# A change to a kernel

A Trainium2 kernel in Tile. Each change is traced through the code before it is run; then its result is given, and at the end why.

## The inputs

From the reference program:

~~~python
D_MODEL = 1024
BATCH = 1
SEQ = 512
DEPTH = 2
HEAD_DIM = 64
SB_HEADS = 4
MLA_HEADS = 4
RWKV_HEADS = 8
SB_WIDTH = SB_HEADS * HEAD_DIM
MLA_WIDTH = MLA_HEADS * HEAD_DIM
RWKV_WIDTH = RWKV_HEADS * HEAD_DIM
MIX_WIDTH = SB_WIDTH + MLA_WIDTH + RWKV_WIDTH
MLA_Q_LORA = 192
MLA_KV_LORA = 128
MLA_NOPE_DIM = 64
MLA_ROPE_DIM = 32
MLA_V_DIM = HEAD_DIM
ROPE_THETA = 10000.0
RWKV_DECAY_LORA = 64
RWKV_AAA_LORA = 64
RWKV_GATE_LORA = 128
RWKV_GN_EPS = 64e-5
SB_COLS = 3 * SB_WIDTH
MLA_COLS = MLA_Q_LORA + MLA_KV_LORA + MLA_ROPE_DIM
RWKV_COLS = 3 * RWKV_WIDTH + RWKV_DECAY_LORA + RWKV_AAA_LORA + RWKV_GATE_LORA
IN_COLS = SB_COLS + MLA_COLS + RWKV_COLS
D_FF = 2816
CONV_WIDTH = 3
Q_BLOCK = 128
LN_EPS = 1e-5
RMS_EPS = 1e-6
DEEPNORM_ALPHA = (2 * DEPTH) ** 0.25
DEEPNORM_BETA = (8 * DEPTH) ** -0.25
N_MIXERS = 2
N_LAYERS_A = (DEPTH + N_MIXERS - 1) // N_MIXERS
N_LAYERS_B = DEPTH // N_MIXERS
LRU_WIDTH = D_MODEL
LRU_HEADS = 4
CONV_WIDTH_2 = 4
LRU_C = 8.0
def setup_inputs(seed=0):
    out = dict(first_inputs(seed))
    for name, value in second_inputs(seed + 1).items():
        if name != "x":
            out[name + "_2"] = value
    return out
def setup_inputs(seed=0):
    import zlib
    import numpy as np
    out = dict(_drawn_inputs(seed))
    spreads = {}
    factors = {'mla_q_norm': 8.0,
     'mla_kv_norm': 8.0,
     'rwkv_w2': 8.0,
     'rwkv_a0': 7.211,
     'rwkv_k_k': 5.611,
     'rwkv_k_a': 4.78,
     'rwkv_gn_g': 8.0,
     'rwkv_gn_b': 8.0,
     'ffn_conv_b': 8.0,
     'norm_mix_g_2': 3.414,
     'lru_b_y_2': 8.0,
     'lru_b_in_2': 5.911,
     'lru_conv_b_2': 5.516,
     'lru_b_a_2': 8.0,
     'lru_b_x_2': 8.0,
     'lru_b_out_2': 22.199,
     'norm_ffn_g_2': 3.641,
     'pool_scale_2': 4.137}
    for name, (base, spread) in spreads.items():
        noise = np.random.default_rng([zlib.crc32(name.encode()), seed]).standard_normal(out[name].shape)
        drawn = base * np.exp(spread * noise) if base else spread * noise
        out[name] = __import__('jax').numpy.asarray(drawn.astype(out[name].dtype))
    for name, factor in factors.items():
        out[name] = (out[name] * factor).astype(out[name].dtype)
    return out
~~~

## The kernel

This version passes the check below. Parts that the changes do not touch are left out, as marked.

~~~python
import math
from contextlib import ExitStack
import numpy as np
import concourse.bass as bass
import concourse.tile as tile
from concourse import mybir
F32 = mybir.dt.float32
F32R = mybir.dt.float32r
AF = mybir.ActivationFunctionType
ALU = mybir.AluOpType
AX = mybir.AxisListType
P = 128
S = 512
D = 1024
NK = D // P
DFF = 2816
NF1 = DFF // P
DFF2 = 4096
NF2 = DFF2 // P
# ... lines 20 to 26 stand in the diff
    if _PCOLS:
        return _PCOLS
    at = 0
    def add(name, n):
        nonlocal at
        _PCOLS[name] = (at, n)
        at += n
    for l in range(DEPTH):
        for n, c in (("mu", 14), ("w0", 4), ("a0", 4), ("kk", 4), ("ka", 4), ("rk", 4), ("gng", 4), ("gnb", 4),
# ... lines 36 to 43 left out
    _PCOLS["_total"] = (at, 0)
    return _PCOLS
def _blk(w):
    k, m = w.shape
    return np.ascontiguousarray(w.reshape(k // P, P, m // P, P).transpose(2, 1, 0, 3))
def _cols(v):
    return np.asarray(v).reshape(-1, P).T
def host_layout(i):
# ... lines 52 to 54 left out
    o["xT"] = np.ascontiguousarray(i["x"][0].T.reshape(NK, P, S))
# ... lines 56 to 61 left out
    wins, winv, smalls = [], [], []
    for l in range(DEPTH):
        mu = i["rwkv_mu"][l]
        r_, k_, v_, lo_, gd_ = mu[:512], mu[512:1024], mu[1024:1536], mu[1536:1664], mu[1664:1792]
        put(f"mu{l}", np.concatenate([_cols(lo_), _cols(gd_), _cols(r_), _cols(k_), _cols(v_)], 1))
        for n, s in (("w0", "rwkv_w0"), ("a0", "rwkv_a0"), ("kk", "rwkv_k_k"), ("ka", "rwkv_k_a"),
# ... lines 68 to 70 left out
        put(f"rk{l}", _cols(i["rwkv_r_k"][l].reshape(-1)))
        put(f"cw{l}", np.concatenate([_cols(i["ffn_conv_w"][l][t]) for t in range(3)], 1))
# ... lines 73 to 77 left out
        put(f"nfg{l}", _cols(i["norm_ffn_g_2"][l]))
        w = i["w_in"][l]
        sb, mla, rw = w[:, :768], w[:, 768:1120], w[:, 1120:]
        kr = mla[:, 320:352]
        krs = np.concatenate([kr[:, 16:], kr[:, :16]], 1)
        cols = [rw[:, 1536:1664], rw[:, 1664:1792]]
# ... lines 84 to 94 stand in the diff
        ukv = i["mla_w_ukv"][l].reshape(128, 4, 128)
        uq2 = np.zeros((P, 512), f)
        uq2[:64] = uq[128:]
        smalls.append(np.concatenate([
            np.concatenate([i["rwkv_w2"][l], i["rwkv_a2"][l]], 0), i["rwkv_g2"][l], uq[:128], uq2,
            ukv[:, :, :64].reshape(128, 256), ukv[:, :, 64:].reshape(128, 256)], 1))
    o["w_in"] = np.stack(wins)
    o["w_inv"] = np.stack(winv)
# ... lines 103 to 105 left out
    for l in range(DEPTH):
        b = _blk(i["ffn_w_up"][l])
        up.append(np.stack([b[:NF1], b[NF1:]], 1))
# ... lines 109 to 114 left out
    def bd(w):
        return w.reshape(4, 2, P, 256).transpose(0, 2, 1, 3)
    o["l_wax"] = np.ascontiguousarray(np.stack([bd(i["lru_w_a_2"][0]), bd(i["lru_w_x_2"][0])], 2))
    o["p_w"] = np.ascontiguousarray(bd(i["pool_w_2"][0]).reshape(2, 2, P, 2, 256).transpose(0, 2, 1, 3, 4))
# ... lines 119 to 122 left out
    put("cw2", np.concatenate([_cols(i["lru_conv_w_2"][0][t]) for t in range(4)], 1))
    put("cb2", _cols(i["lru_conv_b_2"][0]))
    put("ba", _cols(i["lru_b_a_2"][0].reshape(-1)))
    put("bx", _cols(i["lru_b_x_2"][0].reshape(-1)))
# ... lines 127 to 135 left out
    strict = (s64[:, None] < t64[None]).astype(f)
    incl = (s64[:, None] <= t64[None]).astype(f)
    ident = np.eye(P, dtype=f)
    i2 = (s64[:, None] == t64[None]).astype(f)
    kq = (p[:, None] < p[None]).astype(f)
    sel = np.zeros((P, 2), f)
    sel[:64, 0] = 1
    sel[64:, 1] = 1
    bd64 = sel @ sel.T
    selk = np.zeros((P, P), f)
    for r in range(32):
# ... lines 147 to 155 stand in the diff
    for n, a in parts:
        _CON[n] = (at, a.shape[1])
        at += a.shape[1]
    o["con"] = np.concatenate([a for _, a in parts], 1).astype(f)
    inv = 1.0 / (10000.0 ** (np.arange(0, 32, 2, dtype=f) / 32))
    ang = np.arange(S, dtype=f)[None] * inv.astype(f)[:, None]
    rope = np.zeros((P, S), f)
# ... lines 163 to 166 left out
    rst = np.ones((P, S), f)
    rst[:, ::64] = 0
    cnt = np.arange(1, S + 1, dtype=f)
    rc = [np.broadcast_to((1.0 / np.minimum(cnt, f(w))).astype(f), (P, S)) for w in (2, 4, 8, 16)]
    o["con2"] = np.concatenate([rope, rst] + rc, 1).astype(f)
    return o
_CON = {}
_NAMES = ["xT", "prm", "con", "con2", "w_in", "w_inv", "small", "w_o", "w_up", "w_dn", "w_mod", "l_wy",
          "l_win", "l_wout", "l_wax", "p_w", "f_w1", "f_w2"]
class K:
    def __init__(self, ctx, tc, a, out, dbg=None):
        self.tc, self.nc, self.a, self.out, self.dbg = tc, tc.nc, a, out, dbg or {}
        ep = ctx.enter_context
        self.cp = ep(tc.tile_pool(name="cp", bufs=1))
        self.xp = ep(tc.tile_pool(name="xp", bufs=1))
        self.wp = ep(tc.tile_pool(name="wp", bufs=1))
        self.dp = ep(tc.tile_pool(name="dp", bufs=1, space=bass.MemoryType.DRAM))
        self.n = 0
    def nm(self, s):
        self.n += 1
        return f"{s}_{self.n}"
    def slot(self, name="t", shape=(P, S), dt=F32, tag=None, bufs=None):
        pool, dtag, dbufs = self.phase
        if tag == "xh":
            pool, bufs = self.xp, 16
        elif tag is None:
            tag, bufs = dtag, dbufs
        else:
            bufs = bufs or self.tags[tag]
        return pool.tile(list(shape), dt, tag=tag, name=self.nm(name), bufs=bufs)
    def slotr(self, name="r", tag=None):
        return self.slot(name, dt=F32R, tag=tag)
    def ps(self, name="ps", shape=(P, S), tag="ps"):
        bufs = self.pst[tag]
        return self.psp.tile(list(shape), F32, tag=tag, name=self.nm(name), bufs=bufs)
    def tiny(self, w, name="ty"):
        return self.cp.tile([P, w], F32, tag=f"ty{w}", name=self.nm(name), bufs=12)
# ... lines 204 to 214 left out
    def wload(self, src, kk, cols):
        nc = self.nc
        raw = self.wp.tile([P, kk, cols], F32, tag="raw", name=self.nm("raw"), bufs=3)
        nc.sync.dma_start(raw, src)
        hi = self.wp.tile([P, kk, cols], F32R, tag="whi", name=self.nm("whi"), bufs=2)
        lo = self.wp.tile([P, kk, cols], F32R, tag="wlo", name=self.nm("wlo"), bufs=2)
        nc.scalar.activation(hi, raw, AF.Copy)
        nc.vector.tensor_tensor(lo, raw, hi.bitcast(F32), op=ALU.subtract)
        return hi, lo
    def mm3(self, out, w, k, x, start, stop, cols=slice(0, P)):
        hi, lo = w
        xh, xl = x
        nc = self.nc
        nc.tensor.matmul(out, hi[:, k, cols], xh, start=start, stop=False)
        nc.tensor.matmul(out, hi[:, k, cols], xl, start=False, stop=False)
        nc.tensor.matmul(out, lo[:, k, cols], xh, start=False, stop=stop)
    def split(self, t, tag=None):
        nc = self.nc
        hi, lo = self.slotr("xh", tag), self.slotr("xl", tag)
        nc.scalar.activation(hi, t, AF.Copy)
        nc.vector.tensor_tensor(lo, t, hi.bitcast(F32), op=ALU.subtract)
        return hi, lo
    def gemm(self, src, xs):
        ps = self.ps("g")
        nk = len(xs)
        for k0 in range(0, nk, 8):
            kn = min(8, nk - k0)
            w = self.wload(src[:, k0:k0 + kn], kn, P)
# ... lines 243 to 251 left out
    def con(self, name):
        a, n = _CON[name]
        return self.con_t[:, a:a + n]
    def setup(self):
        nc, cp, a = self.nc, self.cp, self.a
        self.prm_t = cp.tile([P, _pcols()["_total"][0]], F32, name="prm_t")
        nc.scalar.dma_start(self.prm_t, a["prm"])
        self.con_t = cp.tile([P, a["con"].shape[1]], F32, name="con_t")
        nc.scalar.dma_start(self.con_t, a["con"])
        self.ident = self.con("ident")
        def mkr(nm_, src):
# ... lines 263 to 272 stand in the diff
        self.omu = cp.tile([P, 28], F32, name="omu")
        self.kap = cp.tile([P, 8], F32, name="kap")
        for l in range(DEPTH):
            nc.vector.tensor_scalar(self.omu[:, 14 * l:14 * l + 14], self.prms(f"mu{l}"), -1.0, 1.0,
                                    op0=ALU.mult, op1=ALU.add)
            nc.vector.tensor_scalar(self.kap[:, 4 * l:4 * l + 4], self.prms(f"ka{l}"), -1.0, 1.0,
                                    op0=ALU.mult, op1=ALU.add)
        self.rope = cp.tile([P, S], F32, name="rope")
        nc.scalar.dma_start(self.rope, a["con2"][:, 0:S])
        self.rst = cp.tile([P, S], F32, name="rst")
        nc.scalar.dma_start(self.rst, a["con2"][:, S:2 * S])
        self.xhl = []
        for k in range(NK):
            t = self.slot("x")
            nc.scalar.dma_start(t, a["xT"][k])
            self.xhl.append(self.split(t, "xh"))
        self.xd = a["xT"]
    def stats_begin(self):
        self.s1 = self.s2 = None
    def stats_add(self, y, mean=True):
        nc = self.nc
        sq = self.slot("sq")
        nc.scalar.activation(sq, y, AF.Square)
        if self.s2 is None:
            self.s1, self.s2 = y, sq
        else:
            n2 = self.slot("s2")
            nc.vector.tensor_tensor(n2, self.s2, sq, op=ALU.add)
# ... lines 301 to 305 left out
    def rows(self, stat, n, tag="ps"):
        ps = self.ps("row", tag=tag)
        for b in range(4):
            self.nc.tensor.matmul(ps[:, b * P:(b + 1) * P], stat[:, b:b + 1].to_broadcast([P, P]), self.ident,
                                  start=True, stop=True)
        return ps
    def stats_end(self, width, eps, mean=True):
        nc = self.nc
        ps = self.ps("st")
        for b in range(4):
            bs = slice(b * P, (b + 1) * P)
# ... lines 317 to 334 left out
        nm = self.tiny(4)
# ... lines 336 to 341 left out
    def layer_norm(self, ys, g, b, keep=False):
        nc = self.nc
        ra, rb = self.stats_end(float(D), 1e-5)
        x, hl = [], []
        xd = self.dp.tile([NK, P, S], F32, tag="xd", name=self.nm("xd"), bufs=2)
        for k in range(NK):
# ... lines 348 to 350 left out
            nc.vector.tensor_tensor(t2, t, rb, op=ALU.add)
            xk = self.slot("x")
            nc.scalar.activation(xk, t2, AF.Identity, scale=self.prm(g, k), bias=self.prm(b, k))
            if keep:
                x.append(xk)
            else:
                nc.scalar.dma_start(xd[k], xk)
                hl.append(self.split(xk, "xh"))
        self.x, self.xhl, self.xd = x, hl, xd
    def rms_mod(self, gcol, scol):
        nc = self.nc
        ra, _ = self.stats_end(float(D), 1e-6, mean=False)
        hl, hs = [], []
        for k in range(NK):
# ... lines 365 to 367 left out
            nc.scalar.activation(h, t, AF.Identity, scale=gcol(k), bias=scol(k))
            hs.append(h)
        return hs
    def modulation(self, i):
        nc = self.nc
        if i == 0:
            cs = self.cp.tile([P, 8], F32, name="cond_s")
            nc.scalar.activation(cs, self.prms("c"), AF.Sigmoid)
            self.cond = self.cp.tile([P, 8], F32, name="cond")
            nc.vector.tensor_tensor(self.cond, cs, self.prms("c"), op=ALU.mult)
        ps = self.ps("mod")
# ... lines 379 to 385 stand in the diff
                    nc.vector.tensor_scalar(n, raw, self.cond[:, k:k + 1], None, op0=ALU.mult)
                else:
                    nc.vector.scalar_tensor_tensor(n, raw, self.cond[:, k:k + 1], acc, op0=ALU.mult, op1=ALU.add)
                acc = n
# ... lines 390 to 402 stand in the diff
        nc.scalar.activation(t, ps, AF.Identity, scale=self.omu[:, 14 * l + j:14 * l + j + 1])
        nc.vector.scalar_tensor_tensor(t[:, 1:], ps[:, 0:S - 1], self.prm(f"mu{l}", j), t[:, 1:],
                                       op0=ALU.mult, op1=ALU.add)
        return t
    def pre_tile(self, n, shape=(P, S), bufs=1):
        return self.slot(n, shape, tag="p_" + n, bufs=bufs)
    def rwkv_pre(self, l, hp, r, k, v, st):
        nc = self.nc
        V, A, G, T = nc.vector, nc.scalar, nc.gpsimd, nc.tensor
        pt_ = self.pre_tile
        wt = self.slot("wt", (P, 2, P), tag="wt", bufs=2)
        nc.sync.dma_start(wt[:, 0], self.a["small"][l, :, hp * P:(hp + 1) * P])
        nc.sync.dma_start(wt[:, 1], self.a["small"][l, :, S + hp * P:S + (hp + 1) * P])
        pw = self.ps("pw", tag="rw")
        T.matmul(pw, wt[0:64, 0], st["wd"][0:64, :], start=True, stop=True)
        cs = pt_("cs")
        A.activation(cs, pw, AF.Sigmoid, bias=self.prm(f"w0{l}", hp))
        pa = self.ps("pa", tag="rw")
        T.matmul(pa, wt[64:128, 0], st["wd"][64:128, :], start=True, stop=True)
        a = pt_("a")
        A.activation(a, pa, AF.Sigmoid, bias=self.prm(f"a0{l}", hp))
        V.tensor_tensor_scan(cs, self.rst, cs, 0.0, op0=ALU.mult, op1=ALU.add)
        pt = pt_("P")
        A.activation(pt, cs, AF.Exp, scale=-CDEC)
        pi = pt_("Pi")
        A.activation(pi, cs, AF.Exp, scale=CDEC)
        km = pt_("km")
        V.tensor_scalar(km, a, self.prm(f"ka{l}", hp), self.kap[:, 4 * l + hp:4 * l + hp + 1], op0=ALU.mult,
                        op1=ALU.add)
        V.tensor_tensor(km, km, k, op=ALU.mult)
        kraw = k
        V.tensor_scalar(kraw, k, self.prm(f"kk{l}", hp), None, op0=ALU.mult)
        sq = pt_("sq")
        A.activation(sq, kraw, AF.Square)
        pss = self.ps("pss", tag="rw")
        for b in range(4):
            T.matmul(pss[:, 2 * b:2 * b + 2], sq[:, b * P:(b + 1) * P], self.con("sel"), start=True, stop=True)
# ... lines 440 to 457 left out
        be = a
        V.tensor_tensor(be, a, kraw, op=ALU.mult)
        V.tensor_tensor(be, be, pi, op=ALU.mult)
        beh = pt_("beh")
        V.tensor_tensor(c3(beh), c3(be), pc, op=ALU.mult)
        ka = pi
        V.tensor_tensor(ka, km, pi, op=ALU.mult)
        kah = km
        V.tensor_tensor(c3(kah), c3(ka), pc, op=ALU.mult)
        R = [self.slot("R", (P, 4, 2, 64), tag="grp") for _ in range(2)]
        al = pt_("al")
        for h in range(2):
            A.activation(c3(al)[:, h:8:2], ar[h][:, :, 0, :], AF.Copy)
        def tr(src):
            ps = self.ps("tr", (P, 4, 2, 64), tag="rw")
            for b in range(4):
                T.transpose(ps[:, b].rearrange("p j t -> p (j t)"), src[:, b * P:(b + 1) * P], self.ident)
            return ps
        pal = tr(al)
        for j in range(2):
            A.activation(R[j][:, :, 0, :], pal[:, :, j, :], AF.Copy)
        pbe = tr(beh)
        nb = self.slot("nb", (P, 4, 2, 64), tag="grp")
        V.tensor_tensor(nb, pbe, nq.unsqueeze(3).to_broadcast([P, 4, 2, 64]), op=ALU.mult)
        pka = tr(kah)
        kt = pt_("kt", (P, 4, 2, 64))
        A.activation(kt, pka, AF.Copy)
        pv = tr(v)
        vt = pt_("vt", (P, 4, 2, 64))
        A.activation(vt, pv, AF.Copy)
        bv = self.slot("bv", tag="grp")
        V.tensor_tensor(bv, v, pb, op=ALU.mult)
        AD = [self.slot("AD", (P, 2, 4, 64), tag="grp") for _ in range(2)]
        Bm, Em = pt_("B", (P, 2, 4, 64)), pt_("E", (P, 2, 4, 64))
        for j in range(2):
            rows = slice(64 * j, 64 * j + 64)
            pad = self.ps("pad", (P, 4, 2, 64), tag="rw")
            pbe2 = self.ps("pbe2", (P, 4, 2, 64), tag="rw")
            for c in range(8):
                o = slice(64 * (c % 2), 64 * (c % 2) + 64)
                rhs = ar[c % 2][rows, c // 2].rearrange("p q t -> p (q t)")
                T.matmul(pad[o, c // 2].rearrange("p q t -> p (q t)"), be[rows, c * 64:c * 64 + 64], rhs,
# ... lines 500 to 510 stand in the diff
        pvv = [self.ps("pvv", (P, 4, 2, 64), tag="rw") for _ in range(2)]
        for j in range(2):
            q = slice(64 * j, 64 * j + 64)
            for c in range(8):
                o = slice(64 * (c % 2), 64 * (c % 2) + 64)
                T.matmul(pbv[o, j, c // 2], Bm[o, j, c // 2], vt[o, c // 2, j, :], start=True, stop=True)
                T.matmul(pvv[c % 2][q, c // 2, 0], vt[o, c // 2, j, :], Em[o, j, c // 2], start=True, stop=True)
                T.matmul(pvv[c % 2][q, c // 2, 1], kt[o, c // 2, j, :], vt[o, c // 2, j, :], start=True, stop=True)
        for j in range(2):
            A.activation(R[j][:, :, 1, :], pbv[:, j], AF.Copy)
        EV, N0 = self.slot("EV", (P, 8, 64), tag="grp"), self.slot("N0", (P, 8, 64), tag="grp")
        for h in range(2):
            A.activation(EV[:, h:8:2], pvv[h][:, :, 0], AF.Copy)
            A.activation(N0[:, h:8:2], pvv[h][:, :, 1], AF.Copy)
        return dict(ar=ar, nb=nb, AD=AD, R=R, bv=bv, pc=pcs, EV=EV, N0=N0, wt=wt)
    def rwkv_inverse(self, sts):
        nc = self.nc
        V = nc.vector
        nu = 8 * len(sts)
        np_ = 4 * nu
        d1 = self.dp.tile([nu, 4, 32, 32], F32, tag="d1", name=self.nm("d1"), bufs=2)
        d2 = self.dp.tile([nu, 4, 32, 32], F32, tag="d2", name=self.nm("d2"), bufs=2)
# ... lines 533 to 539 left out
        x = self.slot("xinv", (P, 1024), tag="big", bufs=2)
        nc.sync.dma_start(x[0:np_], d1.rearrange("u i s t -> (u i) (s t)"))
        tmp = self.slot("tinv", (P, 1024), tag="big", bufs=2)
# ... lines 543 to 545 left out
        for j in range(1, 31):
            n = 31 - j
            sh = [np_, j, n]
# ... lines 549 to 553 left out
    def rwkv_join(self, s, d2, n):
        nc = self.nc
        V, A, T = nc.vector, nc.scalar, nc.tensor
# ... lines 557 to 589 left out
    def rwkv_post(self, l, hp, s, tts, st):
        nc = self.nc
        V, A, T, G = nc.vector, nc.scalar, nc.tensor, nc.gpsimd
        X = s["R"]
# ... lines 594 to 598 left out
        qt = lambda n: self.slot(n, (P, 8, 64), tag="q_" + n, bufs=1)
# ... lines 600 to 602 left out
        for h in range(2):
            o = slice(64 * h, 64 * h + 64)
            c = slice(h, 8, 2)
            pr = self.ps("pr", (P, 4, 2, 64), tag="rw")
# ... lines 607 to 619 left out
        for c in range(1, 7):
            pz = self.ps("pz", (P, 64), tag="rw")
# ... lines 622 to 625 left out
            V.tensor_tensor(Z[:, c], pz, N[:, c], op=ALU.add)
        py = self.ps("py", (P, 8, 64), tag="rw")
        for c in range(1, 8):
            for j in range(2):
                q = slice(64 * j, 64 * j + 64)
# ... lines 631 to 634 left out
        y2 = self.slot("y2", tag="q_y2", bufs=1)
        A.activation(y2, y, AF.Square)
        pst = self.ps("pst", (P, 2, 4, 2), tag="rw")
        for b in range(4):
            T.matmul(pst[:, 0, b], y[:, b * P:(b + 1) * P], self.con("sel"), start=True, stop=True)
            T.matmul(pst[:, 1, b], y2[:, b * P:(b + 1) * P], self.con("sel"), start=True, stop=True)
        pstf = pst.rearrange("p a b j -> p (a b j)")
        m, mm, v, rs, nm = (self.tiny(8) for _ in range(5))
        V.tensor_scalar(m, pstf[:, 0:8], 1.0 / 64, None, op0=ALU.mult)
        V.tensor_scalar(v, pstf[:, 8:16], 1.0 / 64, 64e-5, op0=ALU.mult, op1=ALU.add)
        V.tensor_tensor(mm, m, m, op=ALU.mult)
        V.tensor_tensor(v, v, mm, op=ALU.subtract)
        G.tensor_tensor(rs, v, self.mhalf, op=ALU.pow)
        V.scalar_tensor_tensor(nm, m, -1.0, rs, op0=ALU.mult, op1=ALU.mult)
        pra, prb = self.ps("pra", tag="rw"), self.ps("prb", tag="rw")
        for b in range(4):
            for j in range(2):
                q = slice(64 * j, 64 * j + 64)
                T.matmul(pra[q, b * P:(b + 1) * P], rs[:, 2 * b + j:2 * b + j + 1].to_broadcast([P, 64]), self.ident,
                         start=True, stop=True)
                T.matmul(prb[q, b * P:(b + 1) * P], nm[:, 2 * b + j:2 * b + j + 1].to_broadcast([P, 64]), self.ident,
                         start=True, stop=True)
        V.tensor_tensor(y, y, pra, op=ALU.mult)
        V.tensor_tensor(y, y, prb, op=ALU.add)
        A.activation(y2, y, AF.Identity, scale=self.prm(f"gng{l}", hp), bias=self.prm(f"gnb{l}", hp))
        V.tensor_tensor(y2, y2, s["bv"], op=ALU.add)
        pg = self.ps("pgate", tag="rw")
# ... lines 662 to 741 stand in the diff
        self.tags = dict(grp=20, rk=6)
        win = lambda j: self.gemm(a["w_in"][l, j], self.xhl)
        one = lambda n: self.slot(n, tag="i_" + n, bufs=1)
        st = {}
        lora = self.shift_mix(win(0), l, 0, "i_wd", 1)
        A.activation(lora[0:64], lora[0:64], AF.Tanh)
        st["wd"] = lora
        gd = self.shift_mix(win(1), l, 1, "i_gd", 1)
        A.activation(gd, gd, AF.Sigmoid)
        st["gd"] = gd
        def pre(hp):
            r = self.shift_mix(win(2 + 3 * hp), l, 2 + hp, "rk")
            k = self.shift_mix(win(3 + 3 * hp), l, 6 + hp, "rk")
            v = self.shift_mix(win(4 + 3 * hp), l, 10 + hp, "rk")
# ... lines 756 to 789 stand in the diff
            sqs = []
            for z, (t, n) in enumerate(tiles):
                s_ = self.slot("msq", tag="xh")
                A.activation(s_[0:n], t[0:n], AF.Square)
                sqs.append(s_)
            for b in range(4):
# ... lines 796 to 798 left out
            v = self.tiny(4)
            V.tensor_scalar(v, ps[:, 0:4], 1.0 / width, 1e-6, op0=ALU.mult, op1=ALU.add)
            r = self.tiny(4)
            nc.gpsimd.tensor_tensor(r, v, self.mhalf[:, 0:4], op=ALU.pow)
            return self.rows(r, 4, "at")
        def mla_proj():
            rq = sumrow([(cqa, 128), (cqb, 64)], 192.0)
            V.scalar_tensor_tensor(cqa, cqa, self.prm(f"qn{l}", 0), rq, op0=ALU.mult, op1=ALU.mult)
            V.scalar_tensor_tensor(cqb[0:64], cqb[0:64], self.prm(f"qn{l}", 1)[0:64], rq[0:64], op0=ALU.mult,
                                   op1=ALU.mult)
            rk = sumrow([(ckv, 128)], 128.0)
            V.scalar_tensor_tensor(ckv, ckv, self.prm(f"kvn{l}", 0), rk, op0=ALU.mult, op1=ALU.mult)
            V.tensor_tensor(cqb[64:128], cqb[64:128], self.rope[64:128], op=ALU.mult)
            pk = self.ps("pkr", tag="at")
            T.matmul(pk[64:128], self.con("selk")[64:128, 64:128], cqb[64:128], start=True, stop=True)
            A.activation(cqb[64:128], pk[64:128], AF.Copy)
            wv = self.slot("wv", (P, 256), tag="wv", bufs=1)
            nc.sync.dma_start(wv, a["small"][l, :, 2304:2560])
            vm = []
            for bp in range(2):
                pv = self.ps("mv", tag="at")
                for b in range(2):
                    T.matmul(pv[:, b * 256:(b + 1) * 256], ckv[:, (2 * bp + b) * P:(2 * bp + b + 1) * P], wv,
                             start=True, stop=True)
                t = one(f"vm{bp}")
                A.activation(t, pv, AF.Copy)
                vm.append(t)
# ... lines 826 to 838 stand in the diff
                nc.sync.dma_start(wh[0:64, 128:256], a["small"][l, 0:64, 1536 + h * P:1536 + (h + 1) * P])
                nc.sync.dma_start(wh[:, 256:320], a["small"][l, :, 2048 + h * 64:2048 + (h + 1) * 64])
                pq = self.ps("pq", tag="at")
                T.matmul(pq, wh[:, 0:128], cqa, start=True, stop=False)
                T.matmul(pq, wh[0:64, 128:256], cqb[0:64], start=False, stop=True)
                qt = self.slot("qt", tag="xh")
                A.activation(qt[0:64], pq[0:64], AF.Copy)
                V.tensor_tensor(qt[64:128], pq[64:128], self.rope[64:128], op=ALU.mult)
                pk = self.ps("pk", tag="at")
                T.matmul(pk[0:64], wh[:, 256:320], ckv, start=True, stop=True)
# ... lines 849 to 855 stand in the diff
        def post(hp, sts, d2):
            tts = self.rwkv_join(sts[hp % 2], d2, hp % 2)
            mix[4 + hp] = self.rwkv_post(l, hp, sts[hp % 2], tts, st)
        post(0, sts, d2)
        post(1, sts, d2)
        sts2 = [pre(2), pre(3)]
# ... lines 862 to 864 left out
        vm = mla_proj()
        mla_pair(0, vm)
        mla_pair(1, vm)
        post(2, sts2, d3)
        post(3, sts2, d3)
        self.stats_begin()
        ys = []
        for m in range(NK):
            ps = self.gemm(a["w_o"][l, m], mix)
            y = self.slot("y")
            V.scalar_tensor_tensor(y, self.xin(m), ALPHA, ps, op0=ALU.mult, op1=ALU.add)
            self.stats_add(y)
            ys.append(y)
        self.layer_norm(ys, f"ln1g{l}", f"ln1b{l}")
    def ffn1(self, l):
# ... lines 880 to 886 stand in the diff
            t = self.slot("cv")
            A.activation(t, pa, AF.Identity, scale=self.prm(f"cw{l}", 2 * NF1 + f), bias=self.prm(f"cb{l}", f))
            V.scalar_tensor_tensor(t[:, 1:], pa[:, 0:S - 1], self.prm(f"cw{l}", NF1 + f), t[:, 1:], op0=ALU.mult,
                                   op1=ALU.add)
            V.scalar_tensor_tensor(t[:, 2:], pa[:, 0:S - 2], self.prm(f"cw{l}", f), t[:, 2:], op0=ALU.mult,
                                   op1=ALU.add)
            A.activation(t, t, AF.Gelu)
# ... lines 894 to 899 stand in the diff
            ps = self.gemm(a["w_dn"][l, m], hid)
            y = self.slot("y")
            V.scalar_tensor_tensor(y, self.xin(m), ALPHA, ps, op0=ALU.mult, op1=ALU.add)
            self.stats_add(y)
            ys.append(y)
        self.layer_norm(ys, f"ln2g{l}", f"ln2b{l}", keep=l == DEPTH - 1)
    def lru(self, hs, mod):
        nc, a = self.nc, self.a
        V, A, T = nc.vector, nc.scalar, nc.tensor
        hl = [self.split(h, "xh") for h in hs]
        gate = []
        for m in range(NK):
            ps = self.gemm(a["l_wy"][m], hl)
            u = self.slot("gy")
            A.activation(u, ps, AF.Identity, bias=self.prm("by", m))
            q = self.slot("gq")
            A.activation(q, u, AF.Square)
            V.tensor_scalar(q, q, 2 * 0.044715 * math.sqrt(2 / math.pi), 2 * math.sqrt(2 / math.pi), op0=ALU.mult,
                            op1=ALU.add)
            V.tensor_tensor(q, q, u, op=ALU.mult)
            A.activation(q, q, AF.Sigmoid)
            V.tensor_tensor(u, u, q, op=ALU.mult)
            gate.append(u)
        e = self.cp.tile([P, 8], F32, name="lam_e")
        A.activation(e, self.prms("lam"), AF.Abs)
        A.activation(e, e, AF.Exp, scale=-1.0)
        A.activation(e, e, AF.Ln, bias=1.0)
        n = self.cp.tile([P, 8], F32, name="lam_n")
        V.tensor_scalar(n, self.prms("lam"), -1.0, 0.0, op0=ALU.mult, op1=ALU.max)
        V.tensor_tensor(n, n, e, op=ALU.add)
        pl8 = self.cp.tile([P, 8], F32, name="pl8")
        V.tensor_scalar(pl8, n, 8.0, None, op0=ALU.mult)
        nl8 = self.cp.tile([P, 8], F32, name="nl8")
        V.tensor_scalar(nl8, n, -8.0, None, op0=ALU.mult)
        xr = []
        for m in range(NK):
# ... lines 936 to 945 left out
        for hd in range(4):
            xh = [self.split(xr[2 * hd + k]) for k in range(2)]
            wts = [self.wload(a["l_wax"][hd, :, z], 2, 256) for z in range(2)]
            for m in range(2):
# ... lines 950 to 958 left out
                av = self.slot("av")
# ... lines 960 to 984 left out
    def pool_mix(self, hs, mod):
        nc, a = self.nc, self.a
        V, A = nc.vector, nc.scalar
        ps2 = self.cp.tile([P, 8], F32, name="ps2")
        V.tensor_tensor(ps2, mod[:, 16:24], self.prms("psc"), op=ALU.mult)
        for g in range(4):
# ... lines 991 to 995 left out
            for k in range(2):
                cur = hs[2 * g + k]
                for s in range(g + 1):
                    sh = 1 << s
# ... lines 1000 to 1007 left out
            for m in range(2):
                c = 2 * g + m
                ps = self.ps("pool")
                for k in range(2):
                    self.mm3(ps, w, 2 * (g % 2) + k, pl[k], k == 0, k == 1, cols=slice(m * P, m * P + P))
# ... lines 1013 to 1015 left out
        self.stats_begin()
        for c in range(NK):
            self.stats_add(self.x[c], mean=False)
    def ffn2(self, i, hs, mod):
        nc, a = self.nc, self.a
        V, A = nc.vector, nc.scalar
        hl = [self.split(h, "xh") for h in hs]
        acc = [None] * NK
        self.stats_begin()
        for g in range(2):
            hid = []
            for f in range(16 * g, 16 * g + 16):
# ... lines 1028 to 1032 left out
                hid.append(self.split(h))
            for m in range(NK):
                ps = self.gemm(a["f_w2"][i, m, :, 16 * g:16 * g + 16], hid)
                x = self.slot("x")
                V.scalar_tensor_tensor(x, ps, mod[:, 40 + m:41 + m], self.x[m], op0=ALU.mult, op1=ALU.add)
                self.x[m] = x
                if g == 1:
                    self.stats_add(x, mean=False)
    def pool(self, ctx, name, n, tag="s", pst=None):
        self.pst = pst or dict(ps=8)
        self.psp = ctx.enter_context(self.tc.tile_pool(name=name + "p", bufs=1, space=bass.MemoryType.PSUM))
        self.tags = {}
        self.phase = (ctx.enter_context(self.tc.tile_pool(name=name, bufs=1)), tag, n)
# ... lines 1046 to 1052 stand in the diff
                if l == 0:
                    self.setup()
                self.mixer(l)
                self.tapx(f"ln1_{l}")
            with ExitStack() as c:
# ... lines 1058 to 1071 stand in the diff
        self.stats_begin()
        for k in range(NK):
            self.stats_add(self.x[k], mean=False)
        for i in range(DEPTH):
            mod, gm = mods[i]
            hs = self.rms_mod(lambda k: gm[:, k:k + 1], lambda k: mod[:, k:k + 1])
            self.stats_begin()
            if i == 0:
                self.lru(hs, mod)
            else:
                self.pool_mix(hs, mod)
            self.tap(f"mx_{i}", self.x)
            hs = self.rms_mod(lambda k: gm[:, 8 + k:9 + k], lambda k: mod[:, 24 + k:25 + k])
            self.ffn2(i, hs, mod)
            self.tap(f"ff_{i}", self.x)
        ra, _ = self.stats_end(float(D), 1e-6, mean=False)
        for k in range(NK):
            t = self.slot("fin")
            V.scalar_tensor_tensor(t, self.x[k], self.prm("fng", k), ra, op0=ALU.mult, op1=ALU.mult)
            nc.sync.dma_start(self.out[k], t)
# ... lines 1092 to 1094 left out
def kernel(**inputs):
# ... lines 1096 to 1100 left out
    for n in _NAMES:
        arr = np.ascontiguousarray(host[n])
        arrays["in_" + n] = arr
        a[n] = nc.dram_tensor("in_" + n, arr.shape, mybir.dt.from_np(arr.dtype), kind="ExternalInput").ap()
    out = nc.dram_tensor("out_y", (NK, P, S), F32, kind="ExternalOutput").ap()
# ... lines 1106 to 1110 left out
~~~

## The check

Each version is built for the chip and then run in the instruction-level simulator with its race detector on. The run must end, and the outputs must be finite and agree with the reference within bounds. A version can fail by a data race, a semaphore race, a deadlock, NaN or inf, wrong values, a read of memory that it has not written, or a refusal by the build. The simulator fills memory that was never written with NaN and refuses most reads of bytes that still belong to an earlier tile. Tile gives a tile its slot at its first write; tiles of one tag take their slots in the order in which the code first writes them, while other ready work may be reordered; a deadlock over slots is found when the kernel is built.

## Change 1, to the kernel above

~~~diff
--- before.py
+++ after.py
@@ -20,7 +20,7 @@
 DEPTH = 2
 ALPHA = (2 * DEPTH) ** 0.25
 CDEC = math.exp(-0.5)
-NSLOT = 60
+NSLOT = 56
 BIG = 1e30
 _PCOLS = {}
 def _pcols():
@@ -84,11 +84,10 @@
         for hp in range(4):
             for q in range(3):
                 cols.append(rw[:, q * 512 + hp * P:q * 512 + (hp + 1) * P])
-        cols += [sb[:, :512]]
+        cols += [sb[:, :256]]
         cols += [mla[:, :128], mla[:, 128:192], kr, krs, mla[:, 192:320]]
         wins.append(_blk(np.concatenate(cols, 1)))
-        v = sb[:, 512:768].reshape(2, 4, P, 256).transpose(0, 2, 1, 3)
-        winv.append(np.ascontiguousarray(v))
+        winv.append(np.ascontiguousarray(sb[:, 256:768].reshape(2, 4, P, 2, 256).transpose(3, 0, 2, 1, 4)))
         uq = i["mla_w_uq"][l].reshape(192, 4, 96)
         rp = uq[:, :, 64:]
         uq = np.concatenate([uq, rp[:, :, 16:], rp[:, :, :16]], 2).reshape(192, 512)
@@ -147,9 +146,9 @@
         for a in (64, 96):
             for b in (64, 96):
                 selk[a + r, b + r] = 1
-    parts = [("ident", ident), ("mad", np.concatenate([strict, incl], 1)), ("mbe", np.concatenate([strict, incl], 1)),
-             ("i2", i2), ("kq", kq), ("big", BIG * (1 - kq)), ("neg", -BIG * kq),
-             ("tri", (p[:, None] >= p[None]).astype(f)), ("ones", np.ones((P, P), f)), ("sel", sel), ("bd", bd64),
+    parts = [("ident", ident), ("msk", np.concatenate([strict, incl], 1)),
+             ("i2", i2), ("rev", ident[::-1]), ("neg", -BIG * kq),
+             ("nrev", -BIG * (p[:, None] + p[None] <= P - 1).astype(f)), ("ones", np.ones((P, 1), f)), ("sel", sel), ("bd", bd64),
              ("selk", selk)]
     _CON.clear()
     at = 0
@@ -263,10 +262,11 @@
             t = cp.tile([P, P], F32R, name=nm_)
             nc.scalar.activation(t, src, AF.Copy)
             return t
-        self.tri_r = mkr("tri_r", self.con("tri"))
-        self.ones_r = mkr("ones_r", self.con("ones"))
         self.ident_r = mkr("ident_r", self.ident)
-        self.big_r = mkr("big_r", self.con("big"))
+        self.neg_r = mkr("neg_r", self.con("neg"))
+        self.nrev_r = mkr("nrev_r", self.con("nrev"))
+        self.zero1 = cp.tile([P, 1], F32, name="zero1")
+        nc.vector.memset(self.zero1, 0.0)
         self.one1 = self.con("ones")[:, 0:1]
         self.mhalf = cp.tile([P, 8], F32, name="mhalf")
         nc.vector.memset(self.mhalf, -0.5)
@@ -379,7 +379,7 @@
         for j in range(6):
             acc = None
             for k in range(NK):
-                raw = self.wp.tile([P, 1024], F32, tag="raw", name=self.nm("rawm"), bufs=3)
+                raw = self.slot("rawm", (P, 1024), tag="rawm", bufs=2)
                 nc.sync.dma_start(raw, self.a["w_mod"][i, k * P:(k + 1) * P, j * 1024:(j + 1) * 1024])
                 n = self.slot("acc", (P, 1024), tag="acc", bufs=2)
                 if acc is None:
@@ -390,13 +390,14 @@
             for m in range(8):
                 nc.tensor.matmul(ps[:, j * 8 + m:j * 8 + m + 1], acc[:, m * P:(m + 1) * P], self.one1,
                                  start=True, stop=True)
+            yield
         mod = self.cp.tile([P, 48], F32, name=f"mod{i}")
         nc.vector.tensor_tensor(mod, ps[:, 0:48], self.prms(f"bmod{i}"), op=ALU.add)
         gm = self.cp.tile([P, 16], F32, name=f"gmod{i}")
         for h, (s, g) in enumerate(((1, "nmg"), (4, "nfg"))):
             nc.vector.scalar_tensor_tensor(gm[:, 8 * h:8 * h + 8], mod[:, 8 * s:8 * s + 8], 1.0,
                                            self.prms(f"{g}{i}"), op0=ALU.add, op1=ALU.mult)
-        return mod, gm
+        self.mods.append((mod, gm))
     def shift_mix(self, ps, l, j, tag, bufs=None):
         nc = self.nc
         t = self.slot("mix", tag=tag, bufs=bufs)
@@ -500,11 +501,11 @@
                          start=True, stop=True)
                 T.matmul(pbe2[o, c // 2].rearrange("p q t -> p (q t)"), ka[rows, c * 64:c * 64 + 64], rhs,
                          start=True, stop=True)
-            mad = self.con("mad").rearrange("p (q t) -> p q t", t=64)
+            mad = self.con("msk").rearrange("p (q t) -> p q t", t=64)
             for b in range(4):
                 V.scalar_tensor_tensor(AD[j][:, :, b, :], pad[:, b], nq[:, b, j:j + 1], mad, op0=ALU.mult,
                                        op1=ALU.mult)
-            mbe = self.con("mbe").rearrange("p (q t) -> p q t", t=64)
+            mbe = self.con("msk").rearrange("p (q t) -> p q t", t=64)
             for q, dst in ((0, Bm), (1, Em)):
                 V.tensor_tensor(dst[:, j], pbe2[:, :, q, :], mbe[:, q:q + 1].to_broadcast([P, 4, 64]), op=ALU.mult)
         pbv = self.ps("pbv", (P, 2, 4, 64), tag="rw")
@@ -662,80 +663,71 @@
         T.matmul(pg, s["wt"][:, 1], st["gd"], start=True, stop=True)
         V.tensor_tensor(y2, y2, pg, op=ALU.mult)
         return self.split(y2, "xh")
-    def sb_head(self, h, qc, kc, vt, pav):
+    def sb_pair_(self, hp, qc, kr, vr, pav):
         nc = self.nc
         V, A, T = nc.vector, nc.scalar, nc.tensor
-        j = h % 2
-        r = slice(64 * j, 64 * j + 64)
         X = lambda n: self.slot(n, tag="xh")
-        run = None
-        ws = [None] * 4
-        for kb in range(3, -1, -1):
-            n = S - P * kb
-            pz = self.ps("pz", tag="at")
-            T.matmul(pz[:, 0:n], kc[r, kb * P:kb * P + P], qc[r, kb * P:], start=True, stop=True)
-            w = X("w")
-            A.activation(w[:, 0:n], pz[:, 0:n], AF.Copy)
-            e = X("e")
-            A.activation(e[:, 0:n], w[:, 0:n], AF.Abs)
-            A.activation(e[:, 0:n], e[:, 0:n], AF.Exp, scale=-1.0)
-            A.activation(e[:, 0:n], e[:, 0:n], AF.Ln, bias=1.0)
-            V.scalar_tensor_tensor(e[:, 0:n], w[:, 0:n], 0.0, e[:, 0:n], op0=ALU.max, op1=ALU.add)
-            V.tensor_tensor(e[:, 0:P], e[:, 0:P], self.con("kq"), op=ALU.mult)
-            sh, sl = self.slotr("sh", "xh"), self.slotr("sl", "xh")
-            A.activation(sh[:, 0:n], e[:, 0:n], AF.Copy)
-            V.tensor_tensor(sl[:, 0:n], e[:, 0:n], sh[:, 0:n].bitcast(F32), op=ALU.subtract)
-            pi = self.ps("pi", tag="at")
-            T.matmul(pi[:, 0:n], self.tri_r, sh[:, 0:n], start=True, stop=False)
-            T.matmul(pi[:, 0:n], self.tri_r, sl[:, 0:n], start=False, stop=False)
-            if run is not None:
-                T.matmul(pi[:, P:n], self.ones_r, rh[:, 0:n - P], start=False, stop=False)
-                T.matmul(pi[:, P:n], self.ones_r, rl[:, 0:n - P], start=False, stop=False)
-            T.matmul(pi[:, 0:P], self.ident_r, self.big_r, start=False, stop=True)
-            V.tensor_tensor(w[:, 0:n], w[:, 0:n], pi[:, 0:n], op=ALU.subtract)
-            A.activation(w[:, 0:n], w[:, 0:n], AF.Exp)
-            if kb > 0:
-                if run is not None:
-                    V.tensor_tensor(e[:, P:n], e[:, P:n], run[:, 0:n - P], op=ALU.add)
-                    rh, rl = self.slotr("rh", "xh"), self.slotr("rl", "xh")
-                    A.activation(rh[:, 0:n], e[:, 0:n], AF.Copy)
-                    V.tensor_tensor(rl[:, 0:n], e[:, 0:n], rh[:, 0:n].bitcast(F32), op=ALU.subtract)
-                else:
-                    rh, rl = sh, sl
-                run = e
-            ws[kb] = w
-        for kb in range(4):
-            T.matmul(pav[r, kb * P:], vt[kb // 2][:, (kb % 2) * 256 + h * 64:(kb % 2) * 256 + h * 64 + 64],
-                     ws[kb][:, 0:S - P * kb], start=kb == 0, stop=kb == 3)
-    def mla_head(self, h, qt, kt, vt, pav):
+        for qb in range(4):
+            n = P * (qb + 1)
+            ws = []
+            for j in range(2):
+                r = slice(64 * j, 64 * j + 64)
+                ps = self.ps("ss", tag="at")
+                T.matmul(ps[:, 0:n], qc[r, qb * P:n], kr[r, S - n:S], start=True, stop=False)
+                T.matmul(ps[:, 0:P], self.ident_r, self.nrev_r, start=False, stop=True)
+                w, kp = X("w"), X("kp")
+                A.activation(kp[:, 0:n], ps[:, 0:n], AF.Sigmoid, scale=-1.0)
+                A.activation(w[:, 0:n], ps[:, 0:n], AF.Sigmoid)
+                V.tensor_tensor_scan(kp[:, 0:n], kp[:, 0:n], self.zero1.to_broadcast([P, n]), 1.0, op0=ALU.mult,
+                                     op1=ALU.add)
+                V.tensor_tensor(w[:, 1:n], w[:, 1:n], kp[:, 0:n - 1], op=ALU.mult)
+                ws.append(w)
+            self.av(hp, qb, ws, vr, pav, lambda m: 3 - qb + m)
+    def av(self, hp, qb, ws, vt, pav, blk):
+        nc = self.nc
+        A, T, V = nc.scalar, nc.tensor, nc.vector
+        n = P * (qb + 1)
+        wt = []
+        for j in range(2):
+            pt = self.ps("pt", tag="at")
+            for m in range(qb + 1):
+                T.transpose(pt[:, m * P:m * P + P], ws[j][:, m * P:m * P + P], self.ident)
+            w = self.slot("pT", tag="xh")
+            if j == 0:
+                A.activation(w[:, 0:n], pt[:, 0:n], AF.Copy)
+            else:
+                V.tensor_copy(w[:, 0:n], pt[:, 0:n])
+            wt.append(w)
+        for m in range(qb + 1):
+            kb = blk(m)
+            for j in range(2):
+                h = 2 * hp + j
+                T.matmul(pav[64 * j:64 * j + 64, qb * P:n],
+                         vt[kb // 2][:, (kb % 2) * 256 + h * 64:(kb % 2) * 256 + h * 64 + 64],
+                         wt[j][:, m * P:m * P + P], start=m == 0, stop=m == qb)
+    def mla_pair_(self, hp, qts, kts, vt, pav):
         nc = self.nc
         V, A, T = nc.vector, nc.scalar, nc.tensor
-        r = slice(64 * (h % 2), 64 * (h % 2) + 64)
         sc = 96.0 ** -0.5
         for qb in range(4):
             n = P * (qb + 1)
-            ps = self.ps("ms", tag="at")
-            T.matmul(ps[:, 0:n], qt[:, qb * P:n], kt[:, 0:n], start=True, stop=False)
-            T.matmul(ps[:, qb * P:n], self.ident, self.con("neg"), start=False, stop=True)
-            mx = self.tiny(1)
-            V.tensor_reduce(mx, ps[:, 0:n], axis=AX.X, op=ALU.max)
-            nb = self.tiny(1)
-            V.tensor_scalar(nb, mx, -sc, None, op0=ALU.mult)
-            p = self.slot("p", tag="xh")
-            rs = self.tiny(1)
-            A.activation(p[:, 0:n], ps[:, 0:n], AF.Exp, bias=nb, scale=sc, accum_out=rs)
-            ri = self.tiny(1)
-            V.reciprocal(ri, rs)
-            dg = self.cp.tile([P, P], F32, tag="dg", name=self.nm("dg"), bufs=2)
-            V.tensor_scalar(dg, self.ident, ri, None, op0=ALU.mult)
-            pt = self.ps("pt", tag="at")
-            for kb in range(qb + 1):
-                T.matmul(pt[:, kb * P:kb * P + P], p[:, kb * P:kb * P + P], dg, start=True, stop=True)
-            w = self.slot("pT", tag="xh")
-            A.activation(w[:, 0:n], pt[:, 0:n], AF.Copy)
-            for kb in range(qb + 1):
-                T.matmul(pav[r, qb * P:n], vt[kb // 2][:, (kb % 2) * 256 + h * 64:(kb % 2) * 256 + h * 64 + 64],
-                         w[:, kb * P:kb * P + P], start=kb == 0, stop=kb == qb)
+            ws = []
+            for j in range(2):
+                ps = self.ps("ms", tag="at")
+                T.matmul(ps[:, 0:n], qts[j][:, qb * P:n], kts[j][:, 0:n], start=True, stop=False)
+                T.matmul(ps[:, qb * P:n], self.ident_r, self.neg_r, start=False, stop=True)
+                mx = self.tiny(1)
+                V.tensor_reduce(mx, ps[:, 0:n], axis=AX.X, op=ALU.max)
+                nb = self.tiny(1)
+                V.tensor_scalar(nb, mx, -sc, None, op0=ALU.mult)
+                p = self.slot("p", tag="xh")
+                rs = self.tiny(1)
+                A.activation(p[:, 0:n], ps[:, 0:n], AF.Exp, bias=nb, scale=sc, accum_out=rs)
+                ri = self.tiny(1)
+                V.reciprocal(ri, rs)
+                V.tensor_scalar(p[:, 0:n], p[:, 0:n], ri, None, op0=ALU.mult)
+                ws.append(p)
+            self.av(hp, qb, ws, vt, pav, lambda m: m)
     def mixer(self, l):
         nc, a = self.nc, self.a
         V, A, T = nc.vector, nc.scalar, nc.tensor
@@ -756,34 +748,46 @@
             return self.rwkv_pre(l, hp, r, k, v, st)
         sts = [pre(0), pre(1)]
         d2 = self.rwkv_inverse(sts)
-        sq, sk = [], []
-        for q in range(4):
+        sq = []
+        for q in range(2):
             ps = win(14 + q)
             t = one(f"sq{q}")
-            A.activation(t, ps, AF.Copy, scale=0.125 if q < 2 else 1.0)
-            (sq if q < 2 else sk).append(t)
-        w0 = self.wload(a["w_inv"][l, 0], 4, 256)
-        w1 = self.wload(a["w_inv"][l, 1], 4, 256)
-        sv = []
-        for bp in range(2):
-            pv = self.ps("sbv")
-            for b in range(2):
-                bs = slice((2 * bp + b) * P, (2 * bp + b + 1) * P)
-                o = pv[:, b * 256:(b + 1) * 256]
-                for k in range(NK):
-                    wh, wl = w0 if k < 4 else w1
-                    xh, xl = self.xhl[k]
-                    T.matmul(o, xh[:, bs], wh[:, k % 4], start=k == 0, stop=False)
-                    T.matmul(o, xl[:, bs], wh[:, k % 4], start=False, stop=False)
-                    T.matmul(o, xh[:, bs], wl[:, k % 4], start=False, stop=k == 7)
-            t = one(f"sv{bp}")
-            A.activation(t, pv, AF.Copy)
-            sv.append(t)
+            A.activation(t, ps, AF.Copy, scale=0.125)
+            sq.append(t)
+        kr, vr = [one(f"kr{q}") for q in range(2)], [one(f"vr{q}") for q in range(2)]
+        for kv in range(2):
+            w2 = [self.wload(a["w_inv"][l, kv, q], 4, 256) for q in range(2)]
+            for bp in range(2):
+                ps = self.ps("kv")
+                for b in range(2):
+                    bs = slice((2 * bp + b) * P, (2 * bp + b + 1) * P)
+                    o = ps[:, b * 256:(b + 1) * 256]
+                    for k in range(NK):
+                        wh, wl = w2[k // 4]
+                        xh, xl = self.xhl[k]
+                        T.matmul(o, xh[:, bs], wh[:, k % 4], start=k == 0, stop=False)
+                        T.matmul(o, xl[:, bs], wh[:, k % 4], start=False, stop=False)
+                        T.matmul(o, xh[:, bs], wl[:, k % 4], start=False, stop=k == 7)
+                t = self.slot("kv", tag="kv", bufs=1)
+                A.activation(t, ps, AF.Copy)
+                pr = self.ps("krv", tag="at")
+                if kv == 0:
+                    for b in range(2):
+                        for hp in range(2):
+                            T.transpose(pr[:, hp * 256 + (1 - b) * P:hp * 256 + (2 - b) * P],
+                                        t[:, b * 256 + hp * P:b * 256 + hp * P + P], self.con("rev"))
+                    for hp in range(2):
+                        A.activation(kr[hp][:, (1 - bp) * 256:(2 - bp) * 256], pr[:, hp * 256:hp * 256 + 256], AF.Copy)
+                else:
+                    for b in range(2):
+                        T.matmul(pr[:, (1 - b) * 256:(2 - b) * 256], self.con("rev"), t[:, b * 256:b * 256 + 256],
+                                 start=True, stop=True)
+                    A.activation(vr[1 - bp], pr, AF.Copy)
         def evac(ps, n):
             t = one(n)
             A.activation(t, ps, AF.Copy)
             return t
-        cqa, cqb, ckv = evac(win(18), "cqa"), evac(win(19), "cqb"), evac(win(20), "ckv")
+        cqa, cqb, ckv = evac(win(16), "cqa"), evac(win(17), "cqb"), evac(win(18), "ckv")
         mix = [None] * 8
         def sumrow(tiles, width):
             ps = self.ps("mst", tag="at")
@@ -826,13 +830,13 @@
             return vm
         def sb_pair(hp):
             pav = self.ps("sbo", tag="av")
-            for j in range(2):
-                self.sb_head(2 * hp + j, sq[hp], sk[hp], sv, pav)
+            self.sb_pair_(hp, sq[hp], kr[hp], vr, pav)
             o = self.slot("sbo", tag="xh")
             A.activation(o, pav, AF.Copy)
             mix[hp] = self.split(o, "xh")
         def mla_pair(hp, vm):
             pav = self.ps("mo", tag="av")
+            qts, kts = [], []
             for h in (2 * hp, 2 * hp + 1):
                 wh = self.slot("wh", (P, 320), tag="wh", bufs=1)
                 nc.sync.dma_start(wh[:, 0:128], a["small"][l, :, 1024 + h * P:1024 + (h + 1) * P])
@@ -849,7 +853,9 @@
                 kt = self.slot("kt", tag="xh")
                 A.activation(kt[0:64], pk[0:64], AF.Copy)
                 V.tensor_copy(kt[64:128], cqb[64:128])
-                self.mla_head(h, qt, kt, vm, pav)
+                qts.append(qt)
+                kts.append(kt)
+            self.mla_pair_(hp, qts, kts, vm, pav)
             o = self.slot("mo", tag="xh")
             A.activation(o, pav, AF.Copy)
             mix[2 + hp] = self.split(o, "xh")
@@ -880,7 +886,7 @@
         nc, a = self.nc, self.a
         V, A = nc.vector, nc.scalar
         hid = []
-        self.stats_begin()
+        gen = self.modulation(l)
         for f in range(NF1):
             pa = self.gemm(a["w_up"][l, f, 0], self.xhl)
             pg = self.gemm(a["w_up"][l, f, 1], self.xhl)
@@ -894,6 +900,10 @@
             h = self.slot("hd")
             V.tensor_tensor(h, t, pg, op=ALU.mult)
             hid.append(self.split(h))
+            if f % 3 == 2:
+                next(gen, None)
+        for _ in gen:
+            pass
         self.stats_begin()
         ys = []
         for m in range(NK):
@@ -1046,7 +1056,7 @@
     def build(self):
         nc, a = self.nc, self.a
         V, A = nc.vector, nc.scalar
-        mods = []
+        self.mods = []
         for l in range(DEPTH):
             with ExitStack() as c:
                 self.pool(c, f"mx{l}", 20, "grp", dict(ps=2, rw=3, at=2, av=1))
@@ -1058,14 +1068,13 @@
                 self.pool(c, f"ff{l}", NSLOT)
                 self.ffn1(l)
                 self.tapx(f"ln2_{l}")
-                mods.append(self.modulation(l))
                 if l == DEPTH - 1:
                     for k in range(NK):
                         nc.scalar.dma_start(self.xd[k], self.x[k])
         with ExitStack() as c:
             self.pool(c, "blk2", NSLOT)
             self.x = [self.xin(k) for k in range(NK)]
-            self.second(mods)
+            self.second(self.mods)
     def second(self, mods):
         nc, a = self.nc, self.a
         V, A = nc.vector, nc.scalar
~~~

### Trace

1. Hunks in order.
 - `NSLOT` 60→56.
 - `w_in` drops K columns; `w_inv` becomes [l, kv, q, P, 4, 256].
 - Constants: `mad`/`mbe` become `msk`; `kq`, `big`, `tri` go; `rev`, `nrev` arrive; `ones` is one column.
 - `setup`: `tri_r`, `ones_r`, `big_r` out; `neg_r`, `nrev_r`, `zero1` in.
 - `modulation` becomes a generator, raw tiles in tag `rawm` (2 × 4096 B), and appends to `self.mods`.
 - Masks are renamed in `rwkv_pre`.
 - `sb_pair_`, `av`, `mla_pair_` replace the head functions (tags `xh`, `at`, bank `av`).
 - Mixer: reversed K and V (`kr`, `vr`, tag `kv`, PSUM `ps`/`at`), `win` indices 16 to 18.
 - `mla_pair` collects two heads. `ffn1` drives the generator; `build` uses `self.mods`.

2. Host layout. `wins` now has 2 + 12 + 2 + 3 = 19 blocks: lora 0,1; rwkv 2..13; q 14,15; cqa 16, cqb 17, ckv 18. `win(14 + q)` with q<2 and `win(16)`, `win(17)`, `win(18)` match. `sb[:, 256:768].reshape(2, 4, P, 2, 256).transpose(3, 0, 2, 1, 4)` gives [kv, khalf, P, 4, 256]. `a["w_inv"][l, kv, q]` is [P,4,256], which is what `wload(..., 4, 256)` wants; kv=0 is K (256:512), kv=1 is V.

3. Constants. `one1 = con("ones")[:, 0:1]` works with one column. Every printed use of `mad`, `mbe`, `kq`, `big`, `tri` is replaced. Uses in omitted lines cannot be seen.

4. Space. In the ff phase slots give back 4 × 2048 = 8192 B and `rawm` takes 8192 B: equal. In the mixer `sq0..3, sv0,1` (6 tiles) become `sq0,1, kr0,1, vr0,1` (6), plus `kv` 2048 B. Against that, `dg` returns 1024 B, `con` shrinks from 960 to 577 columns in the affected parts (1532 B), and one [P,P] tile (512 B) is saved. The net is a decrease, before the small `zero1`.

5. Do 56 slots suffice in `ffn1`? `hid` holds 44. In the down projection at m=6, ys 0..6 make 7, old s1 and s2 two, `sq` and `n2` two: 55. The `xin` tile is released once y exists. At m=7: 44+7+2+xin = 54; y reads a finished gemm, after which `hid` frees. The need stays within 56. `ffn2` holds 8 x + 32 hid + a few. `lru` has omitted lines, but its visible holders (x 8, gate 8, xr 8) leave broad room.

6. Generator. `next(gen, None)` runs at f=2,5,8,11,14,17 for j=0..5, and at f=20 the tail makes `mod` and appends. Layer order gives mods[0], mods[1], and `self.cond` is made at i=0. Its `ps("mod")` holds one of 8 banks meanwhile. Could rotation block on that bank? `hid` already stays live while temporaries of the same tag pass through far more than 60 allocations, so slots come from a free pool; seven banks remain. A start=True matmul per column clears bits, not data, and nothing accumulates in that bank. `acc` chains through two buffers: n is written from acc, then acc frees. The removed `stats_begin` has a second call before the stats are used.

7. Reversed K. Token block 2bp+b goes to reversed block 3-2bp-b = 2(1-bp)+(1-b). For bp=0,b=0: pr column (1)·P, then `kr[hp][:, 256:512]`, so block 3. Right. For bp=1,b=1: block 0. The transpose takes `rev` in the identity's place; the Trainium skill states `out = in.T @ identity`, so columns come out reversed. Whether transpose mode accepts any permutation is not said; the fp32 product form supports it. V: `rev` is symmetric, so the matmul reverses rows, and `vr[1 - bp]` at (1-b)·256 fits. All of `kr` and `vr` is written before reading.

8. Stick-breaking maths. Column c of `kr[r, S - n:S]` is key n-1-c. On the first P columns, the key is at or after the query when 127-c ≥ p, so p+c ≤ 127; `nrev` masks exactly those. Old code: exp(z - suffix sum of softplus including itself) = sigmoid(z) × product of sigmoid(-z) over later keys. The scan is kp·state+0 from 1.0, in the operand order of the existing `tensor_tensor_scan(cs, self.rst, cs, 0.0, ...)`. `w[:, 1:n] *= kp[:, 0:n-1]` is the exclusive product; column 0 keeps 1. Masked entries give sigmoid(-1e30)=0 and keep=1: finite. Query 0 gives zero, as before. There is no logarithm or infinite operand.

9. `av`. Block m of w is reversed block 3-qb+m, as the lambda says: qb=0 → 3; qb=3 → 0..3. The two j groups are open together in `pav`, at partitions 0-63 and 64-127. Does one start clear the other? The skill's PSUM page gives the zero region as bank × written quadrants, and these are disjoint quadrants. The next qb's start clears bits only, leaving finished columns. Both outputs use K=128, so no different row tiles share the bank.

10. The score group mixes an fp32 matmul with an F32R mask matmul. Each matmul has both operands of one dtype and both add to fp32 PSUM; start covers 0:n, so the masked columns have bits set. For j=1 the K=64 product on rows 64-127 precedes a full-array matmul, which needs those rows too, so the row tiles conflict and cannot run side by side. The MLA mask on `qb * P:n` is likewise covered.

11. `xh` with 16 buffers. By `mla_pair(1)`, mix 4,5,0,1,2 hold 10. Two qt and two kt make 14, two p make 16. Then pT0 needs a seventeenth? Its write reads `pt`, whose transposes are the last readers of p0, so p0's slot is free by then. pT1 likewise takes p1's slot. Next qb's p waits for av matmuls that depend on nothing later. No cycle, though there is no slack. In `mla_pair(0)` the peak is 8+4+2+2=16. For sb: 4+4+2 in `sb_pair(0)`, 6+4+2 in `sb_pair(1)`.

12. PSUM `at` has two banks: ms, ms, pt, pt are each evacuated by instructions that do not need the next bank. `krv` and `kv` follow suit. `wload` keeps both w2 halves in the two `whi`/`wlo` slots, and the kv=1 loads wait on matmuls already in code before them.

13. MLA normalisation: p × 1/rowsum in place equals the former diagonal product. `ri` is [P,1] fp32. GpSimd gets no PSUM operand; ScalarE and VectorE write SBUF only.

14. Weighing: no fault follows from printed lines. The riskiest access is the seventeenth `xh` demand in `mla_pair(1)`, closed by `T.transpose(pt[:, m * P:m * P + P], ws[j]...)` being p's last read before `pT` is written. The transpose by `rev` is the remaining doubt. The forecast is a pass.

Verdict before the run: it passes the check (chance of passing: 80 in 100).

### Result

The version passed the check.

## Why change 1 passed

A near version deadlocked:

~~~text
DeadlockException: Deadlock detected!
Tile wh_507_2750 (needed by I-2751, InstDMACopy from kernel.py::834) is waiting for a slot of tag 'wh' of pool 'mx0' (bufs=1); all of that tag's slots are held by wh_502_2735.
Tile whi_168_973 (needed by I-975, InstActivation from kernel.py::220) is waiting for a slot of tag 'whi' of pool 'wp' (bufs=2); all of that tag's slots are held by whi_162_961, whi_165_967.
Tile raw_195_1157 (needed by I-1158, InstDMACopy from kernel.py::217) is waiting for a slot of tag 'raw' of pool 'wp' (bufs=3); all of that tag's slots are held by raw_167_971, raw_170_977, raw_190_1124.
[cut]
~~~

From that version to this one:

~~~diff
--- before.py
+++ after.py
@@ -88,5 +88,5 @@
         cols += [mla[:, :128], mla[:, 128:192], kr, krs, mla[:, 192:320]]
         wins.append(_blk(np.concatenate(cols, 1)))
-        winv.append(np.ascontiguousarray(sb[:, 256:768].reshape(4, 2, P, 512).transpose(0, 2, 1, 3)))
+        winv.append(np.ascontiguousarray(sb[:, 256:768].reshape(2, 4, P, 2, 256).transpose(3, 0, 2, 1, 4)))
         uq = i["mla_w_uq"][l].reshape(192, 4, 96)
         rp = uq[:, :, 64:]
@@ -755,25 +755,33 @@
             A.activation(t, ps, AF.Copy, scale=0.125)
             sq.append(t)
-        wkv = [self.wload(a["w_inv"][l, q], 2, S) for q in range(4)]
         kr, vr = [one(f"kr{q}") for q in range(2)], [one(f"vr{q}") for q in range(2)]
-        for b in range(4):
-            bs = slice(b * P, b * P + P)
-            ps = self.ps("kv")
-            for k in range(NK):
-                wh, wl = wkv[k // 2]
-                xh, xl = self.xhl[k]
-                T.matmul(ps, xh[:, bs], wh[:, k % 2], start=k == 0, stop=False)
-                T.matmul(ps, xl[:, bs], wh[:, k % 2], start=False, stop=False)
-                T.matmul(ps, xh[:, bs], wl[:, k % 2], start=False, stop=k == 7)
-            kv = self.slot("kv", tag="kv", bufs=1)
-            A.activation(kv, ps, AF.Copy)
-            rb = 3 - b
-            pr = self.ps("krv", tag="at")
-            for hp in range(2):
-                T.transpose(pr[:, hp * P:hp * P + P], kv[:, hp * P:hp * P + P], self.con("rev"))
-            T.matmul(pr[:, 256:512], self.con("rev"), kv[:, 256:512], start=True, stop=True)
-            for hp in range(2):
-                A.activation(kr[hp][:, rb * P:rb * P + P], pr[:, hp * P:hp * P + P], AF.Copy)
-            V.tensor_copy(vr[rb // 2][:, (rb % 2) * 256:(rb % 2) * 256 + 256], pr[:, 256:512])
+        for kv in range(2):
+            w2 = [self.wload(a["w_inv"][l, kv, q], 4, 256) for q in range(2)]
+            for bp in range(2):
+                ps = self.ps("kv")
+                for b in range(2):
+                    bs = slice((2 * bp + b) * P, (2 * bp + b + 1) * P)
+                    o = ps[:, b * 256:(b + 1) * 256]
+                    for k in range(NK):
+                        wh, wl = w2[k // 4]
+                        xh, xl = self.xhl[k]
+                        T.matmul(o, xh[:, bs], wh[:, k % 4], start=k == 0, stop=False)
+                        T.matmul(o, xl[:, bs], wh[:, k % 4], start=False, stop=False)
+                        T.matmul(o, xh[:, bs], wl[:, k % 4], start=False, stop=k == 7)
+                t = self.slot("kv", tag="kv", bufs=1)
+                A.activation(t, ps, AF.Copy)
+                pr = self.ps("krv", tag="at")
+                if kv == 0:
+                    for b in range(2):
+                        for hp in range(2):
+                            T.transpose(pr[:, hp * 256 + (1 - b) * P:hp * 256 + (2 - b) * P],
+                                        t[:, b * 256 + hp * P:b * 256 + hp * P + P], self.con("rev"))
+                    for hp in range(2):
+                        A.activation(kr[hp][:, (1 - bp) * 256:(2 - bp) * 256], pr[:, hp * 256:hp * 256 + 256], AF.Copy)
+                else:
+                    for b in range(2):
+                        T.matmul(pr[:, (1 - b) * 256:(2 - b) * 256], self.con("rev"), t[:, b * 256:b * 256 + 256],
+                                 start=True, stop=True)
+                    A.activation(vr[1 - bp], pr, AF.Copy)
         def evac(ps, n):
             t = one(n)
~~~

The place most exposed is the K/V projection, because tag `whi` has two buffers. The near version ran `wkv = [self.wload(a["w_inv"][l, q], 2, S) for q in range(4)]` and then kept all four pairs in use across `for b in range(4)`. The first pair's last reader is in block b=3. The matmul of block b=0 at k=4 already needs the third pair, so the first slot is held by readers that come after that need.

The message matches this: `whi_168_973` waits while `whi_162_961` and `whi_165_967` hold both slots. `raw_167_971` and `raw_170_977`, the third and fourth raw tiles by their numbering, stay held, so `raw_195_1157` waits too. The `wh` line is likely downstream of this.

This version loads `w2 = [self.wload(a["w_inv"][l, kv, q], 4, 256) for q in range(2)]`. With two pairs live, every matmul of one `kv` finds both, and the `kv=1` loads wait only on `kv=0` matmuls. The host `reshape(2, 4, P, 2, 256).transpose(3, 0, 2, 1, 4)` supplies that layout.

The deciding rule is that tiles live together must fit the tag's `bufs`. It comes from the code and the message. The kernel before the change also held two pairs, `w0` and `w1`.

The trace in hindsight. The forecast was right. Step 12 decided it: both `w2` halves fit the two `whi`/`wlo` slots, and the next loads wait on earlier matmuls. Step 11 leaves out the 16 `xh` tiles of `self.xhl`, which `pre(2)` and `pre(3)` still read after `post(0)` and `post(1)` in the text. That order is unchanged, and the build found no deadlock. Step 5 rests partly on left-out lines of `stats_add` and `lru`. The result settles the space and slot doubts, and the simulator's acceptance of a transpose through `rev`. The behaviour of that transpose on a chip is not run.

To carry over. When a change alters how weights are split into `wload` calls, count the pairs that the loop keeps live across its outer trips against `bufs` of `whi` and `wlo`, and check that each new load waits only on readers before it.
